# A change to a kernel

A Trainium2 kernel in raw Bass. Each change is traced through the code before it is run; then its result is given, and at the end why.

## The inputs

From the reference program:

~~~python
D_MODEL = 1024
BATCH = 1
SEQ = 1024
DEPTH = 2
DEC_BATCH = 8
DEC_SEQ = 4
PAST_LEN = 8192
PAGE_SIZE = 128
N_EVEN = (DEPTH + 1) // 2
N_ODD = DEPTH // 2
GLA_HEADS = 4
GLA_V_WIDTH = D_MODEL // 2
GLA_DV = GLA_V_WIDTH // GLA_HEADS
GLA_DK = GLA_DV // 2
GLA_K_WIDTH = GLA_HEADS * GLA_DK
GLA_RANK = 16
GLA_TAU = 16.0
GLA_CHUNK = 16
S5_WIDTH = D_MODEL - GLA_V_WIDTH
S5_GROUP = 16
S5_GROUPS = S5_WIDTH // S5_GROUP
S5_STATE = 64
LRU_WIDTH = D_MODEL
LRU_BLOCKS = 8
LRU_BLOCK = LRU_WIDTH // LRU_BLOCKS
LRU_C = 8.0
CONV_WIDTH = 4
D_FF = 4 * D_MODEL
NORM_EPS = 1e-6
EVEN_IN_WIDTH = 2 * GLA_K_WIDTH + 2 * GLA_V_WIDTH + GLA_RANK + S5_WIDTH
kernel_name = 'hybrid_gla_s5_rglru_step'
~~~

The reference program's inputs, by name, type and shape:

~~~text
x_prompt: float32 [1, 1024, 1024]
x_sample: float32 [8, 4, 1024]
state_gla: float32 [1, 8, 4, 64, 128]
state_s5_re: float32 [1, 8, 32, 64]
state_s5_im: float32 [1, 8, 32, 64]
state_lru: float32 [1, 8, 1024]
state_conv: float32 [1, 8, 3, 1024]
norm_mix_even: float32 [1, 1024]
w_in_even: float32 [1, 1024, 2064]
gla_w_a2: float32 [1, 16, 256]
gla_b_a2: float32 [1, 256]
gla_norm: float32 [1, 512]
s5_a_re: float32 [1, 32, 64]
s5_a_im: float32 [1, 32, 64]
s5_log_dt: float32 [1, 32]
s5_b_re: float32 [1, 32, 64, 16]
s5_b_im: float32 [1, 32, 64, 16]
s5_c_re: float32 [1, 32, 16, 64]
s5_c_im: float32 [1, 32, 16, 64]
s5_d: float32 [1, 32, 16]
s5_w_glu: float32 [1, 512, 512]
s5_b_glu: float32 [1, 512]
w_out_even: float32 [1, 1024, 1024]
norm_mix_odd: float32 [1, 1024]
w_in_odd: float32 [1, 1024, 2048]
conv_w: float32 [1, 4, 1024]
conv_b: float32 [1, 1024]
lru_w_r: float32 [1, 8, 128, 128]
lru_b_r: float32 [1, 1024]
lru_w_i: float32 [1, 8, 128, 128]
lru_b_i: float32 [1, 1024]
lru_lam: float32 [1, 1024]
w_out_odd: float32 [1, 1024, 1024]
norm_mlp: float32 [2, 1024]
w_up: float32 [2, 1024, 4096]
w_down: float32 [2, 4096, 1024]
norm_final: float32 [1024]
~~~

## The kernel

This version passes the check below. Parts that the changes do not touch are left out, as marked.

~~~python
from contextlib import ExitStack
import concourse.bass as bass
from concourse import mybir
F32 = mybir.dt.float32
F32R = mybir.dt.float32r
ALU = mybir.AluOpType
ACT = mybir.ActivationFunctionType
P = 128
D = 1024
KT = D // P
SEQ = 1024
NB, NS = 8, 4
T = SEQ + NB * NS
CH = 352
NCH = T // CH
# ... lines 16 to 37 left out
        self.eng, self.sem, self.n, self.var, self.per = eng, sem, 0, None, 0
# ... lines 39 to 45 left out
    def link(self, ins):
        self.run(ins)
        self.wait()
# ... lines 49 to 68 left out
RAW, SLOTS = 2, 4
# ... lines 70 to 108 left out
def trunk_kernel(nc, x_t, w_stream, par_d, par5_d, cst_d, w_a2, w_ri, st_gla, odd_lru, odd_conv,
# ... lines 110 to 116 left out
    with ExitStack() as ctx:
        def sem(name):
            return ctx.enter_context(nc.semaphore(name))
        def sb(stack, name, shape, dt=F32):
            return stack.enter_context(nc.sbuf_tensor(name, shape, dt))
# ... lines 122 to 135 left out
        WH = sb(ctx, "WH", [P, SLOTS, 1024], F32R)
        WL = sb(ctx, "WL", [P, SLOTS, 1024], F32R)
        TT = sb(ctx, "TT", [P, 4, T])
# ... lines 139 to 147 left out
        with ExitStack() as area:
            X0 = sb(area, "X0", [P, KT, T])
        with ExitStack() as area:
# ... lines 151 to 160 left out
            with ExitStack() as s5a:
# ... lines 162 to 172 left out
                p5 = sb(s5a, "p5", [P, NPAR5])
# ... lines 174 to 202 left out
        ms = ctx.enter_context(nc.psum_tensor("ms", [P, 2, 512], F32))
# ... lines 204 to 207 left out
        SS = (SS0[:, :, :], LA[:, 1, 0:NB * P].rearrange("p (s n) -> p s n", s=NB))
        XS = LA[:, 0, :]
        EX = (TT[:, 0, :], E1[:, :])
        EI = (TT[:, 1, :], TT[:, 3, :])
        ZS = [Z2[:, 0, :], Z2[:, 1, :], LA[:, 0, :], TT[:, 3, :]]
        Z_ORDER = (3, 2, 0, 1)
        glb = acc[:, :, :, :].rearrange("p s c n -> p (s c) n")
        SKV = ((5, 1), (0, 3))
        GLB = (3, 4, 5, 0, 1, 2)
        def z_bank(u):
            b = ms[:, 1, :] if u % 2 else glb[:, GLB[4], :] if u < 20 else ms[:, 0, :]
            return b[:, 0:CH]
        par_in, par5_in, cst_in, wa2_in = sem("par_in"), sem("par5_in"), sem("cst_in"), sem("wa2_in")
        x_in = [sem(f"x_in{k}") for k in range(KT)]
        xs_in = [sem(f"xs_in{c}") for c in range(3)]
        xz_out = [sem("xz_out0"), sem("xz_out1")]
        w_first = [sem(f"w_first{r}") for r in range(RAW)]
        w_in = [sem(f"w_in{r}") for r in range(RAW)]
        u_out, m_in, y_out, y_in = sem("u_out"), sem("m_in"), sem("y_out"), sem("y_in")
        m_zero, t_zero, t_out = sem("m_zero"), sem("t_zero"), sem("t_out")
        u_in = [sem("u_in0"), sem("u_in1")]
        z_out, g_out = sem("z_out"), sem("g_out")
        z_in = [sem(f"z_in{k}") for k in range(4)]
        g_in = [sem("g_in0"), sem("g_in1")]
        ss_in, ss_out, s_out = [sem("ss_in0"), sem("ss_in1")], sem("ss_out"), sem("s_out")
# ... lines 233 to 238 stand in the diff
        acc_done = [sem("acc_done0"), sem("acc_done1")]
        acc_read = [sem("acc_read0"), sem("acc_read1")]
        sq_done, ssq_add, first_add = sem("sq_done"), sem("ssq_add"), sem("first_add")
        col_read, rs_done = sem("col_read"), sem("rs_done")
        sum_done, sum_read, rs_ready, x_free = sem("sum_done"), sem("sum_read"), sem("rs_ready"), sem("x_free")
        fin_done, fin_read, fin_sq, fin_add = sem("fin_done"), sem("fin_read"), sem("fin_sq"), sem("fin_add")
        fin_used = sem("fin_used")
        y_ready = sem("y_ready")
        xh_done, xl_done = sem("xh_done"), sem("xl_done")
        h_sq, h_ready = sem("h_sq"), sem("h_ready")
        prep_act, prep_dve, const_ready = sem("prep_act"), sem("prep_dve"), sem("const_ready")
        angle_ready, pt_ready = sem("angle_ready"), sem("pt_ready")
        ur_done, xa_ready, wo_ready = sem("ur_done"), sem("xa_ready"), sem("wo_ready")
        st_ready, z_done = sem("st_ready"), sem("z_done")
        s5_done, s5_read = sem("s5_done"), sem("s5_read")
        g_silu = sem("g_silu")
        lg_dve, lg_act = sem("lg_dve"), sem("lg_act")
        glu_sig, gg_done = sem("glu_sig"), sem("gg_done")
        pair_exps, pair_sums, pair_ready = sem("pair_exps"), sem("pair_sums"), sem("pair_ready")
        qm_zero = sem("qm_zero")
        kx_ready, sc_done, sc_ready = sem("kx_ready"), sem("sc_done"), sem("sc_ready")
        sc_zero = sem("sc_zero")
        kt_done, kt_ready = sem("kt_done"), sem("kt_ready")
# ... lines 262 to 272 left out
        def p5c(name):
            return p5[:, PAR5[name][0]:PAR5[name][1]]
        def c_(name):
            return cst[:, CST[name][0]:CST[name][1]]
        def cut(ap):
            return ap.rearrange("p (c n) -> p c n", n=CH)
        def bank(t):
            return acc[:, t % 2, :, 0:CH]
        def cols_of(c):
            return slice(c * CH, (c + 1) * CH)
# ... lines 283 to 285 left out
        def read_wait(eng, name):
            t = ACC[name]
            eng.wait_ge(acc_read[t % 2], t // 2 + 1)
        def s5_done_wait(eng, name):
            eng.wait_ge(s5_done, S5R[name] + 1)
        def s5_read_wait(eng, name):
            eng.wait_ge(s5_read, S5R[name] + 1)
        def split_wait(eng, n, per=0):
            eng.wait_ge(w_ready, per + (n + 1))
        ident, tri = c_("ident"), c_("tri").rearrange("p (i n) -> p i n", i=NBL)
        def VV(q):
            return (VH0, VH1)[(q + 1) % 2][:, 0:2 * PQ * YW].rearrange("p (r q n) -> p r q n", r=2, q=PQ)
        def HV(q):
            return (VH0, VH1)[(q + 1) % 2][:, :].rearrange("p (r q n) -> p r q n", r=2, q=PQ)
        def YR(q):
            return (VH0, VH1)[(q + 1) % 2][:, 0:L * YW].rearrange("p (l n) -> p l n", l=L)
        def GV(q):
            flat = G if q == 0 else UR[:, :, :].rearrange("p l n -> p (l n)")
            return flat[:, 0:2 * PQ * NC].rearrange("p (r q n) -> p r q n", r=2, q=PQ)
        RS0 = TT[:, 1, :]
        RAW_U = (TT[:, 0, :], G[:, 0:T], Q[:, 0, :], Q[:, 1, :])
        YG = G[:, :].rearrange("p (g n) -> p g n", g=GQ)
        ALR = UR[:, :, :].rearrange("p l n -> p (l n)")[0:LR, 0:T]
        block = ctx.enter_context(nc.Block())
# ... lines 310 to 318 stand in the diff
                sp.dma_start(wa2[16 * half:16 * half + 16, :], w_a2).then_inc(wa2_in, 16)
            def store_u(q):
                sp.wait_ge(ur_done, q + 1)
                sp.dma_start(u_scr[q], UR[:, :, :]).then_inc(u_out, 16)
            def load_u(q):
                sp.wait_ge(u_out, 16 * (q + 1))
                if q >= 2:
                    s5_done_wait(sp, f"ef{q - 2}b")
                src = u_scr[q].rearrange("(g c) l w -> l c g w", g=GQ)
                for j in range(L):
                    sp.dma_start(U[16 * j:16 * j + 16, q % 2, :, :], src[j]).then_inc(u_in[q % 2], 16)
            def store_t(q):
                s5_read_wait(sp, f"ab{q}r")
                sp.dma_start(t_scr[q, 0:P], T7[:, :]).then_inc(t_out, 16)
            def load_m(q):
                sp.wait_ge(t_out, 16 * (q + 1))
                if q >= 1:
                    s5_done_wait(sp, f"ef{q - 1}b")
                rows = t_scr[q]
                sp.dma_start(M[:, :, :, :].rearrange("p l c g -> p l (c g)"),
                             bass.AP(rows.tensor, rows.offset, [[P, P], [16 * P, L], [1, P]])).then_inc(m_in, 16)
            def store_y(q):
                s5_read_wait(sp, f"ef{q}b")
                sp.dma_start(y_scr[q], YG).then_inc(y_out, 16)
# ... lines 343 to 381 left out
            def load_xs(u):
                if u >= 3:
                    sp.wait_ge(xz_out[(u - 3) % 2], 16 * ((u - 3) // 2 + 1))
                sp.dma_start(XS[:, cols_of(u % 3)], x_t[ORDER[u // 3]][:, cols_of(u % 3)]).then_inc(xs_in[u % 3], 16)
# ... lines 386 to 409 left out
            for i, k in enumerate(ORDER):
# ... lines 411 to 415 left out
                sp.dma_start(X[:, k, :], xz_scr[k]).then_inc(x_in[k], 16)
# ... lines 417 to 451 left out
        def _(pe):
            def mm(out, lhs, rhs, start, stop):
                return pe.matmul(out, lhs, rhs, start=start, stop=stop)
            PASSES = ((WH, 0), (WH, 1), (WL, 0))
# ... lines 456 to 458 left out
            def product(t, slots, cols, ops, nk=KT, xn=None, ks=None, free=False, beside=None, passes=PASSES):
                ks = ks or range(nk)
                for at, k in enumerate(ks):
# ... lines 462 to 464 left out
                    for c in range(NCH):
                        for i, (w, x) in enumerate(passes):
                            last = mm(acc[:, t % 2, c, 0:CH], w[:, s, col:col + P], ops[x](k)[:, cols_of(c)],
# ... lines 468 to 475 left out
            def project(name, acc_name, xn=None, ks=None, free=False, beside=None, passes=PASSES):
# ... lines 477 to 479 left out
                product(t, lambda k: n % SLOTS, lambda k: k * P, XOPS, xn=xn, ks=ks, free=free, beside=beside,
                        passes=passes)
            def first_norm():
# ... lines 483 to 485 left out
                for c in range(NCH):
                    mm(acc[:, t % 2, c, 0:CH], ones[:, :], TT[:, 2, cols_of(c)], True, True)
                for c in range(NGC + 1):
                    n = min(GC, T - c * GC)
                    last = mm(acc[0:n, t % 2, 2, CH + c:CH + c + 1], TT[:, 2, c * GC:c * GC + n], ones[:, 0:1], True, True)
                last.then_inc(acc_done[t % 2], 1)
            def norm_sum(r):
                pe.wait_ge(ssq_add, SSQ_N * r)
                for i, (b, lo, hi) in enumerate(NSUM):
                    if i == 2:
                        pe.wait_ge(sum_read, 3 * r - 2)
                    pe.matmul(ms[:, b, 0:hi - lo], ones[:, :], TT[:, 3, lo:hi], start=True, stop=True)\
                      .then_inc(sum_done, 1)
            def project_pair(names, acc_names, xn):
                n, t = STREAM[names[0]], ACC[acc_names[0]]
                for k in range(KT):
                    pe.wait_ge(xl_done, xn + k + 1)
                    for j in range(2):
# ... lines 504 to 509 left out
                        for c in range(NCH):
                            for i, (w, x) in enumerate(PASSES):
                                last = mm(acc[:, (t + j) % 2, c, 0:CH], w[:, (n + j) % SLOTS, k * P:(k + 1) * P],
# ... lines 513 to 518 left out
            def ab_part(q, i):
# ... lines 520 to 524 left out
                if i < PQ:
                    for r in range(2):
                        last = pe.transpose(ms[:, r, g * P:(g + 1) * P], rows[r], ident)
                else:
                    if i == PQ:
                        claim_s5(f"ab{q}r")
                        pe.matmul(ms[:, 0, 0:P], ident, skip[:, :, :].rearrange("p g c -> p (g c)"), start=True, stop=False,
                                  skip_group_check=True)
                    for r in range(2):
                        last = pe.matmul(ms[:, 0, g * 32:(g + 1) * 32], rows[r], CB[:, r, PQ * q + g, :], start=False,
# ... lines 535 to 537 left out
            def cd_part(q, n):
# ... lines 539 to 545 left out
                for e in range(2):
                    h = 64 * e
                    last = mm(ms[h:h + 64, n // 3 % 2, n % 3 * YW:(n % 3 + 1) * YW], WIN[:, r, j, h:h + 64],
# ... lines 549 to 551 left out
            def ef_part(q, i):
# ... lines 553 to 560 left out
                out = [ms[:, e, j % 2 * YW:(j % 2 + 1) * YW] for e in range(2)]
                if i % 2 == 0:
                    for e in range(2):
                        mm(out[e], M[:, :, :, 2 * j + e].rearrange("p l c -> p (l c)"), U[:, q % 2, 2 * j + e, 0:YW], True, False)
                else:
                    for r in range(2):
                        for e in range(2):
                            h = slice(64 * e, 64 * e + 64)
                            last = mm(out[e], WO[h, r, j, :, :].rearrange("p l c -> p (l c)"), HV(q)[h, r, j, 0:YW],
# ... lines 570 to 586 left out
            def logits(p):
                t = ACC[f"lg{p}"]
                claim(t)
                for c in range(NCH):
                    last = mm(acc[:, t % 2, c, 0:CH], WAH[0:LR, p * P:(p + 1) * P], ALH[0:LR, c * CH:(c + 1) * CH], True, True)
                last.then_inc(acc_done[t % 2], 1)
            def values(tiles, beside=None):
                n = STREAM["v0"]
                for j in tiles:
                    t = ACC[f"v{j}"]
                    if j:
                        claim(t)
                    for b in range(3):
                        if j == 0:
                            if b < 2:
                                pe.wait_ge(alr_read, b + 1)
                            else:
                                claim(t)
                        at = (3 * j + b) * GC
                        rows = min(GC, T - at)
                        for k in range(KT):
                            if j == b == k % 2 == 0:
                                pe.wait_ge(w_ready, n + k // 2 + 1)
                            s, col = (n + k // 2) % SLOTS, (k % 2) * 512
                            for i, (w, x) in enumerate(((WH, XH), (WL, XH), (WH, XL))):
                                last = mm(acc[0:rows, t % 2, b, :], x[:, k, at:at + rows], w[:, s, col:col + 512],
                                          k == 0 and i == 0, k == KT - 1 and i == 2)
                            if j == b == 2 and k < KT - 1:
                                last.then_inc(v_free, 1)
                            if b == 2 and k == KT - 1:
                                last.then_inc(acc_done[t % 2], 1)
                            if b == 2 and beside is not None:
                                beside(k)
                        if j == 0 and b < 2:
                            if b == 0:
# ... lines 622 to 627 stand in the diff
            pe.wait_ge(cst_in, 16)
            project("u3", "u3", beside=in_twos(ab_part, 0))
            project("q0", "q0")
            project("g0", "g0", beside=in_twos(cd_part, 0))
            project("q1", "q1", beside=in_twos(ab_part, 1))
            project("k0", "k0", beside=in_twos(cd_part, 1))
            project("g1", "g1", beside=in_twos(ef_part, 0))
            project("k1", "k1", beside=in_twos(ab_part, 2))
            project("g2", "g2", beside=cd_ef(2))
            project("g3", "g3", beside=in_twos(ab_part, 3))
            project("alr", "alr", beside=cd_ef(3), passes=PASSES[0:2])
            values((0,), beside=in_twos(ef_part, 3))
            values((1, 2))
            for m in range(4):
                n, t = STREAM["glu0"] + m // 2, ACC[f"glu{m}"]
                pe.wait_ge(w_ready, n + 1)
                claim(t)
                product(t, lambda k: n % SLOTS, lambda k: (m % 2) * 512 + k * P, XOPS, ks=Z_ORDER,
                        xn=SPLIT["z"] if m == 0 else None)
            read_wait(pe, "glu2")
            vs = V[0:32, NGC, :]
            def gla_front(it):
                p, c, b = it // NGC, it % NGC, it % 2
                pe.wait_ge(pair_ready, p + 1)
                if it >= 1:
                    pe.wait_ge(kt_ready, it)
                pe.transpose(ms[:, 0, 0:P], EE[p][:, c * GC:(c + 1) * GC], ident).then_inc(kt_done, 1)
# ... lines 655 to 686 left out
            def z_unit(u):
# ... lines 688 to 695 left out
                for k in range(4):
                    for i, (w, x) in enumerate(PASSES):
                        last = mm(z_bank(u), w[:, n % SLOTS, col + k * P:col + (k + 1) * P], XOPS[x](4 + k)[:, cols_of(c)],
                                  k == 0 and i == 0, k == 3 and i == 2)
                last.then_inc(ez_done, 1)
            def sample_scores():
                pe.wait_ge(sc_ready, 2 * NGC)
                pe.wait_ge(kt_ready, 2 * NGC)
                for p in range(2):
                    pe.transpose(ms[0:32, 0, p * P:(p + 1) * P], EE[p][:, SEQ:T], ident)
# ... lines 706 to 757 left out
            for h in range(4):
# ... lines 759 to 761 left out
                for c in range(NCH):
                    last = mm(acc[:, t % 2, c, 0:CH], ones[:, :], TT[:, h % 2, cols_of(c)], True, True)
# ... lines 764 to 768 left out
            def first_outputs():
                n, t = STREAM["eo0"], ACC["oute0"]
                split_wait(pe, n)
                for pair in ((0, 1), (2, 3)):
                    for j in range(2):
                        if pair[0] == 0:
                            claim(t + j)
                        for k in pair:
                            if j == 0:
                                pe.wait_ge(xl_done, SPLIT["o"] + k + 1)
                            for c in range(NCH):
                                for i, (w, x) in enumerate(PASSES):
                                    last = mm(acc[:, (t + j) % 2, c, 0:CH],
                                              w[:, n % SLOTS, j * 512 + k * P:j * 512 + (k + 1) * P],
# ... lines 783 to 786 left out
            for j in range(2, KT):
# ... lines 788 to 790 left out
                product(t, lambda k: n % SLOTS, lambda k: (j % 2) * 512 + k * P, XOPS, ks=(2, 3, 0, 1) if last else range(4),
                        free=last)
            def mlp(layer, r):
# ... lines 794 to 797 left out
                def up(n, t, per, xn=None, ks=None):
# ... lines 799 to 801 left out
                    product(t, lambda k: n % SLOTS, lambda k: k * P, XOPS, xn=xn, ks=ks)
                def down(hready, half, base_w, base_t, per):
                    split_wait(pe, base_w + 1, per(4))
                    pe.wait_ge(h_ready, hready)
                    for m in range(KT):
                        t = base_t + m
                        pe.wait_ge(acc_read[t % 2], per(5) + t // 2)
                        product(t, lambda k: (base_w + k) % SLOTS, lambda k: m * P, HOPS[half], nk=2)
                def first_sum():
                    pe.wait_ge(fin_add, SSQ_N)
                    mm(ms[:, 0, 0:CH], ones[:, :], TT[:, 3, cols_of(0)], True, True).then_inc(sum_done, 1)
                def add_square(q):
# ... lines 814 to 817 left out
                    mm(ms[:, c % 2, 0:CH], ones[:, :], TT[:, m % 4, cols_of(c)], m == 0, m == KT - 1)\
                        .then_inc(sum_done if m == KT - 1 else fin_used, 1)
                def last_down(hready, base_w, base_t):
                    split_wait(pe, base_w + 1)
                    pe.wait_ge(h_ready, hready)
                    for c in range(NCH):
                        for m in range(KT):
# ... lines 825 to 831 left out
                            for k in range(2):
                                for i, (w, x) in enumerate(PASSES):
                                    last = mm(acc[:, b // 3, b % 3, 0:CH], w[:, (base_w + k) % SLOTS, m * P:(m + 1) * P],
# ... lines 835 to 860 left out
            def gate_of(n, r):
# ... lines 862 to 867 left out
                for c in range(NCH):
                    last = mm(acc[:, t % 2, c, 0:CH], WRI[:, n % 2, r, :], HB[:, n, c * CH:(c + 1) * CH], True, True)
# ... lines 870 to 897 left out
        def _(act):
            def first_hi(k):
                act.wait_ge(x_in[k], 16)
                act.activation(XH[:, k, :], X0[:, k, :], ACT.Identity, scale=p_col(G_NORM[0], k)).then_inc(xh_done, 1)
            def first_square(k):
                act.wait_ge(xl_done, SPLIT["norm0"] + k + 1)
                act.activation(X0[:, k, :], X0[:, k, :], ACT.Square).then_inc(sq_done, 1)
            def first_root():
                t = ACC["norm0"]
                done_wait(act, "norm0")
                col = acc[:, t % 2, 2, CH:CH + NGC + 1]
# ... lines 909 to 917 left out
            def hi(n, loads=0):
# ... lines 919 to 922 left out
                act.activation(WH[:, n % SLOTS, :], WR[:, n % RAW, :], ACT.Copy).then_inc(w_hi, 1)
            def hi_groups(n, m):
                act.wait_ge(w_first[n % RAW], 16 * (n // RAW + 1))
                raw = WR[:, n % RAW, :].rearrange("p (k c) -> p k c", c=P)[:, :, 0:m]
                out = WH[:, n % SLOTS, :].rearrange("p (k g c) -> p k g c", k=KT, c=2 * m)
# ... lines 928 to 930 left out
            def residual(r):
# ... lines 932 to 949 left out
                else:
                    for m in range(KT):
# ... lines 952 to 961 left out
                        if r == 3:
                            hi(STREAM[f"outo{m}"] + SLOTS)
# ... lines 964 to 966 left out
                for i, (b, lo, up) in enumerate(NSUM):
                    act.wait_ge(sum_done, 3 * (r - 1) + i + 1)
                    act.activation(RS[:, lo:up], ms[:, b, 0:up - lo], ACT.Ln, bias=few[:, 0:1], scale=1.0 / D)\
# ... lines 970 to 972 left out
            def last_norm():
                def root(c):
                    act.wait_ge(sum_done, 9 + c + 1)
                    row = RS[:, cols_of(c)]
                    act.activation(row, ms[:, c % 2, 0:CH], ACT.Ln, bias=few[:, 0:1], scale=1.0 / D).then_inc(sum_read, 1)
# ... lines 978 to 988 left out
                        row = m % 4 if c else (m - 1) % 3 if m else 3
                        act.activation(TT[:, row, cols_of(c)], X[:, m, cols_of(c)], ACT.Square).then_inc(fin_sq, 1)
                        if c and m == 4:
                            root(c - 1)
                root(NCH - 1)
            def read_ab(q):
                s5_done_wait(act, f"ab{q}t")
                act.activation(WIN[:, :, :, :].rearrange("p r g n -> p r (g n)"), ms[:, :, :], ACT.Copy).then_inc(s5_read, 1)
                s5_done_wait(act, f"ab{q}r")
                if q:
                    act.wait_ge(t_out, 16 * q)
                act.activation(T7[:, :].rearrange("p (c g) -> p g c", g=GQ), ms[:, 0, 0:P].rearrange("p (g c) -> p g c", g=GQ), ACT.Copy).then_inc(s5_read, 1)
            def read_cd_front(q):
                s5_done_wait(act, f"cd{q}a")
                if q >= 2:
                    act.wait_ge(z_done, q - 1)
                flat = VV(q).rearrange("p r q n -> p (r q n)")
                act.activation(flat[:, 0:6 * YW].rearrange("p (b n) -> p b n", b=2), ms[:, :, 0:3 * YW], ACT.Copy)\
                   .then_inc(s5_read, 1)
            def read_cd_back(q):
                flat = VV(q).rearrange("p r q n -> p (r q n)")
                s5_done_wait(act, f"cd{q}b")
                act.activation(flat[:, 6 * YW:8 * YW], ms[:, 0, 0:2 * YW], ACT.Copy).then_inc(s5_read, 1)
# ... lines 1012 to 1019 stand in the diff
                    act.activation(G[:, 4 * half * YW:4 * (half + 1) * YW].rearrange("p (j e n) -> p e j n", e=2, n=YW),
                                   ms[:, :, 0:2 * YW].rearrange("p e (j n) -> p e j n", n=YW), ACT.Copy).then_inc(s5_read, 1)
            def read_u(q):
                t = ACC[f"u{q}"]
                done_wait(act, f"u{q}")
                if q >= 2:
                    act.wait_ge(first_add, 1)
                act.activation(cut(RAW_U[q]), bank(t), ACT.Copy).then_inc(acc_read[t % 2], 1)
            def read_plain(name, out, func=ACT.Copy, **more):
                t = ACC[name]
                done_wait(act, name)
                act.activation(cut(out), bank(t), func, **more).then_inc(acc_read[t % 2], 1)
            def gelu(q):
                act.wait_ge(y_in, 16 * GQ * (q + 1))
                if 0 < q < NG - 1:
                    act.wait_ge(z_out, 16 * q)
                if q == NG - 1:
                    act.wait_ge(lg_dve, 4)
                z = TT[:, 3 if q == NG - 1 else 2, :]
                act.activation(z[:, 0:SEQ].rearrange("p (n l) -> p l n", l=L), YR(q)[:, ::-1, NB:YW], ACT.Gelu_apprx_tanh)
                act.activation(z[:, SEQ:T].rearrange("p (n s) -> p s n", s=NS), YR(q)[:, :L - NS - 1:-1, 0:NB],
                               ACT.Gelu_apprx_tanh).then_inc(z_done, 1)
            def decays():
                act.wait_ge(g_out, 16 * 4)
                read_plain("lg0", TT[:, 0, :], ACT.Identity, bias=p_col("b_a2", 0))
                act.wait_ge(wo_ready, NG)
                read_plain("lg1", TT[:, 3, :], ACT.Identity, bias=p_col("b_a2", 1))
# ... lines 1047 to 1052 stand in the diff
            def silu(h):
                read_wait(act, f"g{h}")
                act.activation(TT[:, 0, :], TT[:, 0, :], ACT.Silu).then_inc(g_silu, 1)
                act.wait_ge(g_silu, h + 1)
                act.dma_start(g_scr[h], TT[:, 0, :]).then_inc(g_out, 16)
            act.wait_ge(const_ready, 1)
            act.activation(few[:, 2:3], few[:, 0:1], ACT.Identity)
            act.wait_ge(par_in, 16)
            first_hi(0)
            act.wait_ge(w_first[0], 16)
# ... lines 1063 to 1083 stand in the diff
            first_square(3)
            first_hi(7)
            hi(3)
            for k in range(4, KT):
                first_square(k)
            def read_values(j):
                t = ACC[f"v{j}"]
                done_wait(act, f"v{j}")
                act.wait_ge(col_read, 2)
                for b in range(3):
                    c = 3 * j + b
                    n = GC if c < NGC else 32
                    last = act.activation(V[0:n, c, :], acc[0:n, t % 2, b, :], ACT.Identity, scale=rs_col[0:n, c:c + 1])
                last.then_inc(acc_read[t % 2], 1)
            def turn_table(q):
                table = (PT0, PT1)[(q + 1) % 2]
                act.wait_ge(angle_ready, q + 1)
                act.activation(table[:, 1], table[:, 1], ACT.Sin)
                act.activation(table[:, 0], table[:, 0], ACT.Sin, bias=few[:, 1:2]).then_inc(pt_ready, 1)
            read_u(0)
            hi(4)
            read_u(1)
            hi(5)
            read_u(2)
# ... lines 1108 to 1116 left out
            read_cd(0)
            done_wait(act, "g0")
            hi(9)
            silu(0)
            read_ab(1)
            done_wait(act, "q1")
            hi(10)
            turn_table(2)
            read_cd(1)
            done_wait(act, "k0")
            hi(11)
            read_ef(0)
            done_wait(act, "g1")
            hi_groups(STREAM["alr"], 16)
            silu(1)
            read_ab(2)
            gelu(0)
            turn_table(3)
            done_wait(act, "k1")
            hi(13)
            read_cd(2)
            read_ef(1)
            done_wait(act, "g2")
            hi(14)
            silu(2)
            read_ab(3)
# ... lines 1143 to 1151 stand in the diff
            read_wait(act, "alr")
# ... lines 1153 to 1160 stand in the diff
                act.activation(EI[p], LA[:, p, :], ACT.Exp, scale=-1.0 / 16)
                act.activation(gs[p][:, 2:5, :], gs[p][:, 2:5, :], ACT.Exp, scale=1.0 / 16)
                act.activation(GB[p][:, :, :, :], GB[p][:, :, :, :], ACT.Exp, scale=1.0 / 16).then_inc(pair_exps, 1)
            def pair_rest(p):
                act.wait_ge(pair_sums, 2 * p + 2)
                act.activation(EX[p], EX[p], ACT.Exp, scale=1.0 / 16).then_inc(pair_exps, 1)
            pair_decays(0)
            read_values(0)
            pair_rest(0)
            gelu(3)
            read_values(1)
            for i in range(2):
                act.wait_ge(v_free, 2 * (i + 1))
                hi(17 + i)
            def z_hi(k):
                act.activation(XH[:, k, :], ZS[k], ACT.Copy).then_inc(xh_done, 1)
            act.wait_ge(z_done, NG)
            z_hi(3)
            act.wait_ge(z_in[2], 16)
            z_hi(2)
            read_values(2)
            for k in range(2):
                act.wait_ge(z_in[k], 16)
                z_hi(k)
            hi(19)
            def read_kt(it):
# ... lines 1187 to 1189 left out
                act.activation(KTR[:, it % 2, :], ms[:, 0, 0:P], ACT.Copy).then_inc(kt_ready, 1)
# ... lines 1191 to 1249 left out
            def mlp(layer):
# ... lines 1251 to 1257 left out
                def step(at, per5, per4, loads, half, following):
                    t, n = t0 + 2 + 10 * at, w0 + 6 + 4 * at
                    for j in range(2):
                        hidden(t + j, per5, per4 + (h0 + 2 * (at + 1) + j), 2 * half + j, j)
# ... lines 1262 to 1311 left out
            for n in range(2):
                read_wait(act, f"xb{n}")
                hi(STREAM[f"xb{n}"] + SLOTS)
            act.wait_ge(lam_dve, 2)
            for n in range(KT - 1):
                decays_of(n)
                if n:
                    gelu_gate(n - 1)
                    hi(STREAM[f"gate{n - 1}"] + SLOTS)
# ... lines 1321 to 1323 left out
                if n < KT - 2:
                    read_wait(act, f"xb{n + 2}")
                    hi(STREAM[f"xb{n + 2}"] + SLOTS)
# ... lines 1327 to 1330 left out
            hi(STREAM[f"gate{KT - 2}"] + SLOTS)
# ... lines 1332 to 1346 left out
            hi(STREAM[f"gate{n}"] + SLOTS)
# ... lines 1348 to 1356 left out
        def _(dve):
            step = Chain(dve, dve_step)
            link = step.link
            def tt(out, a, b, op):
                return dve.tensor_tensor(out, a, b, op)
# ... lines 1362 to 1366 left out
            def first_lo(k):
                dve.wait_ge(xh_done, SPLIT["norm0"] + k + 1)
                stt(XL[:, k, :], X0[:, k, :], p_col(G_NORM[0], k), XH[:, k, :].bitcast(F32), ALU.mult, ALU.subtract)\
                    .then_inc(xl_done, 1)
            def first_sum(k):
# ... lines 1372 to 1374 left out
                tt(TT[:, 2, :], X0[:, 0, :] if k == 1 else TT[:, 2, :], X0[:, k, :], ALU.add).then_inc(first_add, 1)
# ... lines 1376 to 1386 left out
            def read_row(name, row, rows=P):
                t = ACC[name]
                done_wait(dve, name)
                return tt(cut(row), acc[0:rows, t % 2, :, 0:CH], cut(RS0[0:rows]), ALU.mult).then_inc(acc_read[t % 2], 1)
            def read_g(h):
                if h:
                    dve.wait_ge(g_out, 16 * h)
                read_row(f"g{h}", TT[:, 0, :])
            def lo_w(n, per=0):
                dve.wait_ge(w_hi, per + (n + 1))
                tt(WL[:, n % SLOTS, :], WR[:, n % RAW, :], WH[:, n % SLOTS, :].bitcast(F32), ALU.subtract)\
                    .then_inc(w_ready, 1)
            def lo_groups(n, m):
                dve.wait_ge(w_hi, n + 1)
                raw = WR[:, n % RAW, :].rearrange("p (k c) -> p k c", c=P)[:, :, 0:m]
                out = WH[:, n % SLOTS, :].rearrange("p (k g c) -> p k g c", k=KT, c=2 * m)
                for g in range(LR // (2 * m)):
                    last = tt(out[:, :, g, m:2 * m], raw, out[:, :, g, 0:m].bitcast(F32), ALU.subtract)
                last.then_inc(w_ready, 1)
            def cmul(out, a, b, t, neg=False):
                link(tt(t[0], a[0], b[0], ALU.mult))
                link(tt(t[1], a[1], b[1], ALU.mult))
                tt(out[0], t[0], t[1], ALU.subtract).then_inc(dve_step, 1)
                step.n += 1
                step.wait()
                link(tt(t[0], a[0], b[1], ALU.mult))
                link(tt(t[1], a[1], b[0], ALU.mult))
# ... lines 1414 to 1419 stand in the diff
            link(dve.memset(CB[:, :, :, :], 0.0))
            link(dve.memset(pw[:, :, 0, :], 0.0))
            link(dve.memset(pw[:, 0, 0, :], 1.0))
            dve.wait_ge(par_in, 16)
            first_lo(0)
            dve.wait_ge(w_part, 1)
            tt(WL[:, 0, 0:512], WR[:, 0, 0:512], WH[:, 0, 0:512].bitcast(F32), ALU.subtract).then_inc(w_half, 1)
# ... lines 1427 to 1432 stand in the diff
            for e in range(2):
                h = slice(64 * e, 64 * e + 64)
                dve.tensor_copy(CB[h, 0, :, 16 * e:16 * e + 16], cb[0][h])
                link(dve.tensor_scalar(CB[h, 1, :, 16 * e:16 * e + 16], cb[1][h], -1.0, None, ALU.mult))
            dve.wait_ge(prep_act, 1)
            are, aim = p5c("a_re"), p5c("a_im")
            link(tt(sm[:, 1, :], sm[:, 0, :], aim, ALU.mult))
            tt(sm[:, 2, :], sm[:, 0, :], are, ALU.mult).then_inc(prep_dve, 1)
            def reduce(x, t, near=None):
                link(dve.tensor_scalar(t, x if near is None else near, 0.15915494309189535, MAGIC, ALU.mult, ALU.add))
                link(dve.tensor_scalar(t, t, MAGIC, None, ALU.subtract))
                for part in (TWO_PI_1, TWO_PI_2):
                    link(stt(x, t, -part, x, ALU.mult, ALU.add))
            def clamp(x):
                return dve.tensor_scalar(x, x, 3.1415925, -3.1415925, ALU.min, ALU.max)
            link(dve.tensor_scalar(sm[:, 12, :], sm[:, 1, :], float(L), None, ALU.mult))
            link(dve.tensor_copy(sm[:, 6, :], sm[:, 1, :]))
# ... lines 1450 to 1461 stand in the diff
            link(tt(a1[0], sm[:, 3, :], rot[:, 0, :], ALU.mult))
# ... lines 1463 to 1473 stand in the diff
            link(tt(sm[:, 8, :], sm[:, 8, :], sm[:, 9, :], ALU.add))
            link(dve.reciprocal(sm[:, 10, :], sm[:, 8, :]))
            first_lo(6)
            link(tt(sm[:, 8, :], sm[:, 5, :], are, ALU.mult))
            link(tt(sm[:, 9, :], a1[1], aim, ALU.mult))
            link(tt(sm[:, 8, :], sm[:, 8, :], sm[:, 9, :], ALU.add))
            link(tt(sm[:, 6, :], sm[:, 8, :], sm[:, 10, :], ALU.mult))
            link(tt(sm[:, 8, :], a1[1], are, ALU.mult))
            link(tt(sm[:, 9, :], sm[:, 5, :], aim, ALU.mult))
            link(tt(sm[:, 8, :], sm[:, 8, :], sm[:, 9, :], ALU.subtract))
            link(tt(sm[:, 7, :], sm[:, 8, :], sm[:, 10, :], ALU.mult))
            first_lo(7)
            lo_w(2)
            def over(ap, shape):
                return ap.broadcast_to(shape)
            g16 = [P, 16, 16]
            coef = [over(sm[:, 6 + r, :].unsqueeze(2), g16) for r in range(2)]
            tq = [TT[:, 3, 256 * n:256 * (n + 1)].rearrange("p (g c) -> p g c", c=16) for n in range(4)]
            link(tt(tq[0], coef[0], bb[0], ALU.mult))
            link(tt(tq[1], coef[1], bb[1], ALU.mult))
            link(tt(tq[2], coef[0], bb[1], ALU.mult))
# ... lines 1495 to 1500 stand in the diff
            tn = [TT[:, 3, 512 * n:512 * (n + 1)].rearrange("p (g n) -> p g n", g=PQ) for n in range(2)]
            def power_rows(first, last, q):
                d = 1 if last > first else -1
                stop = last + d
                return [over(pw[:, r, first:(stop if stop >= 0 else None):d, PQ * q:PQ * (q + 1)]
                             .rearrange("p l g -> p g l").unsqueeze(3), shp) for r in range(2)]
            def build_xa(q):
                if q:
                    s5_done_wait(dve, f"ab{q - 1}r")
                else:
                    dve.wait_ge(cst_in, 16)
                tt(skip[:, :, :], over(p5c("d")[:, GQ * q:GQ * (q + 1)].unsqueeze(2), [P, GQ, 16]),
                   over(ident[:, P - 16:P].unsqueeze(1), [P, GQ, 16]), ALU.mult)
                b = [over(bb[r][:, PQ * q:PQ * (q + 1), :].unsqueeze(2), shp) for r in range(2)]
                cmul((XA[:, 0], XA[:, 1]), power_rows(L - 1, 0, q), b, tx).then_inc(xa_ready, 1)
                dve.wait_ge(xa_ready, q + 1)
            def build_wo(q):
                if q:
                    s5_done_wait(dve, f"ef{q - 1}b")
                c = [over(cb[r][:, PQ * q:PQ * (q + 1), :].unsqueeze(2), shp) for r in range(2)]
                cmul((WO[:, 0], WO[:, 1]), power_rows(L, 1, q), c, tx, neg=True).then_inc(wo_ready, 1)
                dve.wait_ge(wo_ready, q + 1)
            def build_angles(q):
                shape = [P, PQ, NC]
# ... lines 1525 to 1536 left out
            h0 = p5[:, PAR5["h0_re"][0]:PAR5["h0_im"][1]].rearrange("p (r g b) -> p r g b", r=2, b=NB)
# ... lines 1538 to 1696 left out
            for c in range(NCH):
                tt(ALR[:, c * CH:(c + 1) * CH], acc[0:LR, t % 2, c, 0:CH], RS0[0:LR, c * CH:(c + 1) * CH], ALU.mult)\
# ... lines 1699 to 1796 left out
            for p in range(2):
                tt(KX[0:32, p, 0:NB * P].rearrange("p (s n) -> p s n", s=NB),
                   over(ms[0:32, 0, p * P:(p + 1) * P].unsqueeze(1), [32, NB, P]),
# ... lines 1800 to 1807 left out
            for p in range(2):
                dve.wait_ge(skv_done, p + 1)
                for b in range(2):
                    half = SS[p][:, 4 * b:4 * b + 4, :]
                    tt(half, half, glb[:, GLB[SKV[p][b]], :].rearrange("p (s n) -> p s n", s=4), ALU.add).then_inc(sst_ready, 1)
# ... lines 1813 to 1849 left out
            def residual(r, t, before=None):
# ... lines 1851 to 1875 left out
                if r == 1:
                    for j in range(KT):
# ... lines 1878 to 1880 left out
                        dve.wait_ge(x_in[ORDER[j]], 32)
# ... lines 1882 to 1891 left out
                for m in range(KT):
# ... lines 1893 to 1900 left out
                    lo_w(STREAM[f"outo{m}"] + SLOTS)
            def mlp(layer):
# ... lines 1903 to 1909 left out
                def step(at, per5, per8, half, following):
# ... lines 1911 to 1914 left out
                    hidden_lo(per8 + 2 * (h + 1), 2 * half, 0)
# ... lines 1916 to 1918 left out
                    hidden_lo(per8 + 2 * (h + 2), 2 * half + 1, 1)
# ... lines 1920 to 1935 left out
            def last_norm(t):
# ... lines 1937 to 1939 left out
                for c in range(NCH):
                    for m in range(KT):
# ... lines 1942 to 1946 left out
                        tt(X[:, m, cols_of(c)], X[:, m, cols_of(c)], acc[:, b // 3, b % 3, 0:CH], ALU.add)\
# ... lines 1948 to 1969 left out
            def take_xb(n):
# ... lines 1971 to 1974 left out
                step.run(tt(cut(XP[:, 3:3 + 2 * CH]), acc[:, t % 2, 0:2, 0:CH], cut(RS[:, 0:2 * CH]), ALU.mult))
                step.run(tt(XP[:, 3 + 2 * CH:3 + SEQ], acc[:, t % 2, 2, 0:SEQ - 2 * CH], RS[:, 2 * CH:SEQ], ALU.mult))
                tt(smp[:, :, 3:7], acc[:, t % 2, 2, SEQ - 2 * CH:CH].rearrange("p (b s) -> p b s", b=NB),
# ... lines 1978 to 2021 left out
            for n in range(2):
                take_xb(n)
                conv(n)
                lo_w(STREAM[f"xb{n}"] + SLOTS)
# ... lines 2026 to 2028 left out
            lo_w(STREAM["xb2"] + SLOTS)
            for n in range(1, KT - 1):
                take_gate(n - 1)
                use_gate(n - 1)
                lo_w(STREAM[f"gate{n - 1}"] + SLOTS)
                recur(n)
                if n < KT - 2:
                    take_xb(n + 2)
                    conv(n + 2)
                    lo_w(STREAM[f"xb{n + 2}"] + SLOTS)
            take_gate(KT - 2)
            use_gate(KT - 2)
            lo_w(STREAM[f"gate{KT - 2}"] + SLOTS)
# ... lines 2042 to 2052 left out
            lo_w(STREAM[f"gate{KT - 1}"] + SLOTS)
# ... lines 2054 to 2060 left out
def kernel(**inputs):
# ... lines 2062 to 2067 left out
    x_t = np.ascontiguousarray(tok.T).reshape(KT, P, T)
# ... lines 2069 to 2124 left out
    for name, a in (("x_t", x_t), ("w_stream", w_stream), ("par", par), ("par5", par5), ("cst", cst),
# ... lines 2126 to 2145 left out
~~~

## The check

Each version is built for the chip and then run in the instruction-level simulator with its race detector on. The run must end, and the outputs must be finite and agree with the reference within bounds. A version can fail by a data race, a semaphore race, a deadlock, NaN or inf, wrong values, a read of memory that it has not written, or a refusal by the build. The simulator fills memory that was never written with NaN and refuses most reads of bytes that still belong to an earlier tile.

## Change 1, to the kernel above

~~~diff
--- before.py
+++ after.py
@@ -233,6 +233,7 @@
         odd_in, wri_in = sem("odd_in"), [sem("wri_in0"), sem("wri_in1")]
         y_sent, small_out = sem("y_sent"), sem("small_out")
         w_hi, w_ready, v_free = sem("w_hi"), sem("w_ready"), sem("v_free")
+        warm_ready, warm_done = sem("warm_ready"), sem("warm_done")
         alr_read, al_hi, al_lo = sem("alr_read"), sem("al_hi"), sem("al_lo")
         wa_hi, wa_lo = sem("wa_hi"), sem("wa_lo")
         w_part, w_half = sem("w_part"), sem("w_half")
@@ -310,9 +311,9 @@
         @block.sync
         def _(sp):
             sp.dma_start(par[:, :], par_d).then_inc(par_in, 16)
-            sp.dma_start(X0[:, 0, :], x_t[0]).then_inc(x_in[0], 16)
-            sp.dma_start(p5[:, :], par5_d).then_inc(par5_in, 16)
-            for k in range(1, KT):
+            for k in range(KT):
+                if k == 6:
+                    sp.dma_start(p5[:, :], par5_d).then_inc(par5_in, 16)
                 sp.dma_start(X0[:, k, :], x_t[k]).then_inc(x_in[k], 16)
             sp.dma_start(cst[:, :], cst_d).then_inc(cst_in, 16)
             for half in range(LR // 16):
@@ -622,6 +623,12 @@
                                 pe.wait_ge(al_lo, 1)
                                 pe.wait_ge(wa_lo, 1)
                             logits(b)
+            def warm_up():
+                pe.wait_ge(warm_ready, 1)
+                for i in range(26):
+                    last = mm(ms[:, 1, 0:CH], WL[:, SLOTS - 1, 0:P], WL[:, SLOTS - 1, P:P + CH], True, True)
+                last.then_inc(warm_done, 1)
+            warm_up()
             project_pair(("u0", "u1"), ("u0", "u1"), SPLIT["norm0"])
             project("u2", "u2")
             first_norm()
@@ -1012,8 +1019,8 @@
             def read_cd(q):
                 read_cd_front(q)
                 read_cd_back(q)
-            def read_ef(q):
-                for half in range(2):
+            def read_ef(q, halves=(0, 1)):
+                for half in halves:
                     s5_done_wait(act, f"ef{q}{'ab'[half]}")
                     if q and half == 0:
                         act.wait_ge(y_out, 16 * q)
@@ -1047,6 +1054,7 @@
                 for p in range(2):
                     act.wait_ge(lg_dve, p + 1)
                     act.activation(TT[:, 3 * p, :], TT[:, 3 * p, :], ACT.Exp).then_inc(act_step, 1)
+                read_ef(3, (0,))
                 for p in range(2):
                     act.wait_ge(act_step, p + 1)
                     act.activation(TT[:, 3 * p, :], TT[:, 3 * p, :], ACT.Ln, bias=1.0).then_inc(lg_act, 1)
@@ -1063,21 +1071,18 @@
             act.activation(WH[:, 0, 0:512], WR[:, 0, 0:512], ACT.Copy).then_inc(w_part, 1)
             act.activation(WH[:, 0, 512:1024], WR[:, 0, 512:1024], ACT.Copy).then_inc(w_hi, 1)
             hi(1)
+            for k in range(1, 6):
+                first_hi(k)
             act.wait_ge(par5_in, 16)
             act.activation(sm[:, 0, :], p5c("log_dt"), ACT.Exp).then_inc(prep_act, 1)
-            first_hi(1)
             act.wait_ge(prep_dve, 1)
             act.activation(sm[:, 3, :], sm[:, 2, :], ACT.Exp)
             act.activation(sm[:, 4, :], sm[:, 2, :], ACT.Exp, scale=float(L)).then_inc(prep_act, 1)
             act.wait_ge(prep_dve, 2)
             act.activation(rot[:, 1, :], sm[:, 6, :], ACT.Sin)
             act.activation(rot[:, 0, :], sm[:, 7, :], ACT.Sin, bias=few[:, 1:2]).then_inc(prep_act, 1)
-            first_hi(2)
-            first_hi(3)
             first_square(0)
-            first_hi(4)
             first_square(1)
-            first_hi(5)
             hi(2)
             first_square(2)
             first_hi(6)
@@ -1143,9 +1148,8 @@
             gelu(1)
             done_wait(act, "g3")
             hi(15)
-            read_cd_front(3)
+            read_cd(3)
             silu(3)
-            read_cd_back(3)
             read_ef(2)
             act.wait_ge(wa2_in, 16 * LR // 16)
             act.activation(WAH[0:LR, :], wa2[0:LR, :], ACT.Copy).then_inc(wa_hi, 1)
@@ -1153,8 +1157,7 @@
             act.activation(ALH[0:LR, :], ALR[:, :], ACT.Copy).then_inc(al_hi, 1)
             hi(16)
             decays()
-            gelu(2)
-            read_ef(3)
+            read_ef(3, (1,))
             def pair_decays(p):
                 act.wait_ge(pair_sums, 2 * p + 1)
                 act.activation(EX[p], LA[:, p, :], ACT.Exp, scale=1.0 / 16).then_inc(pair_exps, 1)
@@ -1414,6 +1417,8 @@
                 if neg:
                     return stt(out[1], t[0], -1.0, t[1], ALU.mult, ALU.subtract)
                 return tt(out[1], t[0], t[1], ALU.add)
+            link(dve.memset(TT[:, 0, 0:P + CH], 1.0))
+            tt(WL[:, SLOTS - 1, 0:P + CH], TT[:, 0, 0:P + CH], TT[:, 0, 0:P + CH], ALU.mult).then_inc(warm_ready, 1)
             dve.memset(ones[:, :], 1.0)
             dve.memset(few[:, 0:1], EPS)
             dve.memset(few[:, 1:2], 1.5707963267948966).then_inc(const_ready, 1)
@@ -1427,6 +1432,8 @@
             dve.wait_ge(w_hi, 1)
             tt(WL[:, 0, 512:1024], WR[:, 0, 512:1024], WH[:, 0, 512:1024].bitcast(F32), ALU.subtract).then_inc(w_ready, 1)
             lo_w(1)
+            for k in range(1, 6):
+                first_lo(k)
             dve.wait_ge(par5_in, 16)
             cb = [p5c(n).rearrange("p (g c) -> p g c", c=16) for n in ("c_re", "c_im")]
             bb = [p5c(n).rearrange("p (g c) -> p g c", c=16) for n in ("b_re", "b_im")]
@@ -1450,12 +1457,10 @@
             reduce(sm[:, 6, :], sm[:, 5, :])
             link(clamp(sm[:, 6, :]))
             stt(sm[:, 7, :], sm[:, 6, :], -1.0, sm[:, 6, :], ALU.mult, ALU.min).then_inc(prep_dve, 1)
-            first_lo(1)
             reduce(sm[:, 12, :], sm[:, 5, :])
             link(dve.tensor_scalar(sm[:, 11, :], sm[:, 12, :], CUT12, None, ALU.add))
             link(dve.tensor_scalar(sm[:, 11, :], sm[:, 11, :], CUT12, None, ALU.subtract))
             link(tt(sm[:, 13, :], sm[:, 12, :], sm[:, 11, :], ALU.subtract))
-            first_lo(2)
             dve.wait_ge(prep_act, 3)
             sc2 = (sm[:, 8, :], sm[:, 9, :])
             a1 = (pw[:, 0, 1, :], pw[:, 1, 1, :])
@@ -1463,11 +1468,8 @@
             link(tt(a1[1], sm[:, 3, :], rot[:, 1, :], ALU.mult))
             for n in (1, 2, 4):
                 t = [TT[:, 3, 64 * r:64 * r + 16 * n].rearrange("p (k g) -> p k g", g=16) for r in range(2)]
-                if n > 1:
-                    first_lo(2 + n // 2)
                 link(cmul([pw[:, r, n + 1:2 * n + 1, :] for r in range(2)], [pw[:, r, 1:n + 1, :] for r in range(2)],
                           [pw[:, r, n, :].unsqueeze(1).broadcast_to([P, n, 16]) for r in range(2)], t))
-            first_lo(5)
             link(dve.tensor_scalar(sm[:, 5, :], a1[0], 1.0, None, ALU.subtract))
             link(tt(sm[:, 8, :], are, are, ALU.mult))
             link(tt(sm[:, 9, :], aim, aim, ALU.mult))
@@ -1495,6 +1497,7 @@
             link(tt(tq[3], coef[1], bb[0], ALU.mult))
             link(tt(bb[0], tq[0], tq[1], ALU.subtract))
             link(tt(bb[1], tq[2], tq[3], ALU.add))
+            dve.wait_ge(warm_done, 1)
             lo_w(3)
             shp = [P, PQ, L, 16]
             tx = [TT[:, 3, 512 * n:512 * (n + 1)].rearrange("p (g l c) -> p g l c", g=PQ, l=L) for n in range(2)]
~~~

### Trace

1. The hunks in order.
   - Semaphores: `warm_ready` and `warm_done` are added.
   - SP: the `p5` load moves from after X0 tile 0 to before tile 6.
   - PE: `warm_up` issues 26 matmuls from `WL` slot 3 into `ms` bank 1, before `project_pair`.
   - ACT: `read_ef` gains a `halves` argument.
   - ACT: `decays` gains `read_ef(3, (0,))` between its Exp loop and its Ln loop.
   - ACT prologue: `first_hi(1)` to `first_hi(5)` are gathered after `hi(1)`.
   - ACT: `read_cd_front(3)`, `silu(3)`, `read_cd_back(3)` becomes `read_cd(3)`, `silu(3)`.
   - ACT: after `decays()`, `gelu(2)` and `read_ef(3)` become `read_ef(3, (1,))`.
   - DVE: a memset of `TT[:, 0, 0:480]` and a product into `WL[:, 3, 0:480]` are added.
   - DVE: `first_lo(1)` to `first_lo(5)` are gathered after `lo_w(1)`.
   - DVE: `dve.wait_ge(warm_done, 1)` is put before `lo_w(3)`.

2. Is the warm-up operand written before it is read, and is it legal? `link(dve.memset(TT[:, 0, 0:P + CH], 1.0))` fills 480 columns and waits through the chain. The `tt` then writes `WL[:, 3, 0:480]` and increments `warm_ready`. PE waits for 1, takes columns 0 to 127 as stationary and 128 to 479 as moving. The width 352 fits one bank of 512 fp32, and the destination is PSUM. Every byte read has a writer under that name, and `WL` is declared F32R like the other matmul operands. The Trainium skill's DVE page says a same-engine read after write needs a semaphore; `link` supplies it.

3. Can slot 3 be overwritten while the warm-up reads it? The first ordinary write to `WL` slot 3 is `lo_w(3)`, since 3 % 4 = 3. The new `dve.wait_ge(warm_done, 1)` stands just before it. Earlier writes go to slots 0, 1 and 2. The increment sits on matmul 26, and the skill's TensorE page says matmuls complete in program order, so it covers all 26. The write is ordered.

4. Does `ms` bank 1 or `TT` row 0 meet a later user? The next printed PE writer of `ms` is `ab_part(0, ...)` beside `u3`, later on the same queue. ACT first reads `ms` after `s5_done`, which PE raises later still. For `TT` row 0, `read_u(0)` writes it after `done_wait` on `u0`. PE produces `u0` after `warm_up`, which waited on `warm_ready`, raised after the DVE read of row 0. Both chains close.

5. Do the gathered splits deadlock the prologue? `first_hi(k)` waits only on `x_in[k]`. Its five increments follow `first_hi(0)`, so `xh_done` reaches 6. `first_lo(1)` needs 2 and `first_lo(5)` needs 6, so DVE proceeds. ACT then runs Exp on `log_dt` after `par5_in`. SP issues `p5` after tiles 0 to 5, and nothing printed makes those X0 loads wait. ACT waits `prep_dve` 1 and 2; DVE produces both after its own `first_lo(5)`. DVE waits `prep_act` 1 and 3, both before `first_square(0)`. `first_hi(6)` needs only the ACT queue and `x_in[6]`, and `first_lo(6)` stands behind `prep_act` 3. No cycle appears. `first_square(0)` waits `xl_done` 1, so X0 tile 0 is not squared before DVE has read it.

6. Does `read_cd(3)` break the s5 order? The front waits `z_done` at q − 1 = 2, which `gelu(0)` and `gelu(1)` meet; `gelu(1)` is printed before it. `read_cd_back(3)` waits `cd3b`, which PE makes in `cd_ef(3)` beside `alr`. ACT now reaches `silu(3)` after `cd3b`, not before. `silu(3)` waits for the DVE read of `g3`. For its own ACC claim, `alr` reuses the parity of an earlier accumulator read by DVE. `read_g(3)` itself waits `g_out` 48, three earlier stores. The DVE order around it is left out; nothing printed closes a cycle.

7. Does `read_ef(3, (0,))` inside `decays` wait on something behind it? It stands after the reads of `lg0` and `lg1` and after both Exp. PE issues `logits(0)` and `logits(1)` after blocks b = 0 and b = 1 of `values((0,))`, and `ef_part(3, ...)` runs at b == 2. ACT has by then released both logit accumulators. The half also waits `y_out` 48, that is `store_y(0..2)`; `store_y(2)` follows `read_ef(2)`, which ACT issues earlier. Splitting the halves keeps `ef3a` before `ef3b`. What DVE must give `ef_part(3)` is in left-out lines.

8. Where does `gelu(2)` go? The printed calls after the change are `gelu(0)` after `read_ab(2)`, `gelu(1)` before the `g3` wait, and `gelu(3)` after `pair_rest(0)`. The hunk after `hi(16)` deletes `gelu(2)`, and no hunk adds it. The `decays` body is printed whole across its lines and the hunk: it holds `read_plain`, Exp, `read_ef(3, (0,))` and Ln, and no gelu. The left-out ACT span 1108 to 1116 lies before `read_cd(0)`, so quarter 2 cannot be ready there. The span 1191 to 1249 lies after the wait examined next.

9. What counts on it? Each `gelu` ends with `.then_inc(z_done, 1)`. Before the change, the values run 1, 2, 3, 4 for q = 0, 1, 2, 3. Now they run 1 for `gelu(0)`, 2 for `gelu(1)`, 3 for `gelu(3)`. ACT then reaches `act.wait_ge(z_done, NG)`. NG is 4: `gelu(3)` takes the `q == NG - 1` branch that writes `TT[:, 3, :]`, and `ZS[3]` is that same row. So ACT waits for 4 with its own queue having given 3.

10. Could another increment lift it to 4? All printed increments of `z_done` are in `gelu`, and the passing version's four already reach NG, so a further source would be surplus. A later ACT call cannot help: the Trainium skill states that the ScalarE queue is strict FIFO, so nothing behind the wait starts.

11. Might ACT stop even earlier, at `gelu(3)`? It waits `y_in` 16·GQ·4. The SP lines that load y and store z are left out; if the quarter-3 load stands behind a wait for `z_done` 3, the stop comes there. It is the same outcome with an earlier place.

12. Weighing: the warm-up, the reordered splits and the split `read_ef` close on printed lines, or leave only unseen DVE order open. The lost `gelu(2)` is certain on every schedule: ACT cannot pass `wait_ge(z_done, NG)`, so `z_hi` never runs, `xh_done` stays short, and the later projections of z starve. The missing quarter would also give wrong values, but the run stops before any output. The forecast is a hang.

Verdict before the run: it deadlocks (chance of passing: 3 in 100).

### Result

The version deadlocked.

~~~text
DeadlockException: Deadlock detected!
simulate(): machine quiescent with 56 timeline(s) still parked — deadlock:
  core 0 I-175: parked on SemWait { wait: SyncWait { sync_type: semaphore, id: 191, ant_name: Some("z_done"), wait_mode: sem_ge_imm, wait_value: Some(3), wait_reg: None }, receive_overhead_ns: 0 }
  core 0 I-1890: parked on SemWait { wait: SyncWait { sync_type: semaphore, id: 162, ant_name: Some("acc_read1"), wait_mode: sem_ge_imm, wait_value: Some(8), wait_reg: None }, receive_overhead_ns: 29 }
~~~

## Trying a fix

Steps 8 and 9 found this fault: no call of `gelu(2)` remains. I-175 is parked on `z_done` 3, the count that only `gelu(3)` could still give. I-1890 is parked on `acc_read1` 8, likely PE's claim for `v2`, so ACT likely never reaches `read_values(0)`, an earlier stop than step 9's. The call must return before `pair_decays(0)`; directly after `decays()` keeps the split reads.

~~~diff
--- before.py
+++ after.py
@@ -1158,4 +1158,5 @@
             hi(16)
             decays()
+            gelu(2)
             read_ef(3, (1,))
             def pair_decays(p):
~~~

With the call back, `z_done` runs 1, 2, 3, 4 in quarter order, so both the wait for 3 and ACT's wait for NG can be met. `gelu(2)` stands after `decays()` as in the passing version, and its input needs `store_y(2)`, which follows `read_ef(2)`. The new risk is that `read_ef(3, (0,))` now precedes it: a left-out user of the y buffer might have relied on the old order. That seems less likely than a pass. Chance of passing: 85 in 100.

The patched version passed the check.

The run confirms that restoring `gelu(2)` ends the deadlock and that the order with the split `read_ef` passes; the patched version was not run on a chip. The patch cures the fault and keeps every other hunk, none of which was tested alone. The first try's "must return before `pair_decays(0)`" rests on a guess at left-out lines: the printed ones show only that the third increment has to come without `gelu(3)`.

## Why change 1 failed

A wait for at least a count passes only if enough increments can come from instructions that do not themselves stand behind it. Before the change, four printed calls of `gelu` gave the four counts that NG asks for, in quarter order, with none to spare.

The count comes from the code. The Trainium skill states that the ScalarE queue is strict FIFO, and it names unsatisfiable semaphore waits among the causes of hangs, so a chip would hang too (not run).

The trace in hindsight. The forecast was right. Steps 8 and 9 decided it: the call is deleted, and three increments face a wait for 4.

Step 9 is false in "ACT then reaches `act.wait_ge(z_done, NG)`" and in "its own queue having given 3": the message shows a wait for 3 unmet, so at most 2 were given and ACT did not get past `gelu(3)`. Step 11 had raised that earlier stop on left-out SP lines, and the result confirms that `gelu(3)` never finished, though not which wait held ACT there or before it.

Step 2 is also false in "like the other matmul operands": `TT`, declared with the default F32, is a moving operand in `norm_sum`; nothing turns on it.

Steps 6 and 7 left the DVE order open. The patched version keeps `read_cd(3)` and the split `read_ef`, and its pass settles those doubts for the simulator.

To carry over. When a change moves calls about on an engine's queue, pair each deleted call with its re-insertion, and recount the increments of the semaphore it raises against the largest value waited for and the waits along the way.
